# A change to a kernel

A Trainium2 kernel in Tile. Each change is traced through the code before it is run; then its result is given, and at the end why.

## The inputs

From the reference program:

~~~python
D_MODEL = 1024
BATCH = 1
SEQ = 1024
DEPTH = 1
DEC_BATCH = 8
DEC_SEQ = 1
PAST_LEN = 8192
PAGE_SIZE = 128
BRANCH_W = D_MODEL // 2
N_BRANCH = 3
CONV_W = 3
CONV_GROUPS = 8
CHUNK = 128
SGU_HEADS = 8
SGU_HEAD_DIM = BRANCH_W // SGU_HEADS
POOL_WINDOWS = (2, 4, 8, 16)
POOL_GROUPS = len(POOL_WINDOWS)
POOL_GROUP_DIM = BRANCH_W // POOL_GROUPS
POOL_BUF = max(POOL_WINDOWS) - 1
EPS = 1e-6
IN_SIZES = (BRANCH_W, BRANCH_W, BRANCH_W, BRANCH_W,
            BRANCH_W, BRANCH_W, BRANCH_W,
            BRANCH_W, BRANCH_W,
            D_MODEL, D_MODEL, D_MODEL)
IN_COLS = sum(IN_SIZES)
IN_SPLITS = [int(s) for s in np.cumsum(IN_SIZES)[:-1]]
kernel_name = 'hybrid_conv_sgu_pool_decoder_step'
_first_inputs = setup_inputs
_narrow_inputs = setup_inputs
~~~

The reference program's inputs, by name, type and shape:

~~~text
x_prompt: float32 [1, 1024, 1024]
x_sample: float32 [8, 1, 1024]
c_prompt: float32 [1, 1024]
c_sample: float32 [8, 1024]
state_conv: float32 [1, 8, 2, 512]
state_pool: float32 [1, 8, 15, 512]
w_ada: float32 [1, 1024, 3072]
b_ada: float32 [1, 3072]
norm_g: float32 [1, 1024]
w_in: float32 [1, 1024, 7680]
conv_w: float32 [1, 3, 512]
conv_b: float32 [1, 512]
lnv_g: float32 [1, 512]
lnv_b: float32 [1, 512]
sgu_w: float32 [1, 8, 128, 128]
sgu_b: float32 [1, 8, 128]
pool_w: float32 [1, 4, 128, 128]
pool_b: float32 [1, 512]
pool_scale: float32 [1, 512]
w_branch: float32 [1, 3, 512, 1024]
w_out: float32 [1, 1024, 1024]
final_g: float32 [1024]
~~~

## The kernel

This version passes the check below. Parts that the changes do not touch are left out, as marked.

~~~python
from contextlib import ExitStack
import numpy as np
import concourse.bass as bass
import concourse.tile as tile
from concourse import mybir
from concourse._compat import with_exitstack
from concourse.masks import make_identity
F32 = mybir.dt.float32
F32R = mybir.dt.float32r
AF = mybir.ActivationFunctionType
ALU = mybir.AluOpType
AX = mybir.AxisListType
P = 128
D = 1024
W = 512
SEQ = 1024
NS = 8
T = SEQ + NS
CN = 344
NC = T // CN
KD = D // P
KW = W // P
NH = 8
EPS = 1e-6
SLOT = 1040
NSLOT = 47
NG1 = 6
EARLY = 2
HP, HS = SEQ // 2, NS // 2
H = HP + HS
HC = H // 2
GC = ((0, 416, 4), (416, 356, 4), (772, 252, 2), (SEQ, NS, 1))
QC = ((0, 416, 4, None), (416, 360, 4, 96), (776, 256, 2, 252))
OC = ((128, 388, 4), (644, 388, 4), (0, 256, 2))
OE = 128
WIN = (2, 4, 8, 16)
def f32(ap):
    return ap.bitcast(F32)
@with_exitstack
def hybrid_step_kernel(ctx: ExitStack, tc: tile.TileContext, ins, outs):
    nc = tc.nc
    ctx.enter_context(tc.manual_schedule())
    cp = ctx.enter_context(tc.tile_pool(name="const", bufs=1))
    sp = ctx.enter_context(tc.tile_pool(name="slots", bufs=NSLOT))
    sm = ctx.enter_context(tc.tile_pool(name="small", bufs=2))
    pp = ctx.enter_context(tc.tile_pool(name="psum", bufs=8, space=bass.MemoryType.PSUM))
    dp = ctx.enter_context(tc.tile_pool(name="spill", bufs=1, space=bass.MemoryType.DRAM))
    def S(name, cols=SLOT, dt=F32, rows=P):
        return sp.tile([rows, cols], dt, tag="T", name=name)
    def S3(name, a, b, dt=F32):
        return sp.tile([P, a, b], dt, tag="T", name=name)
    def DR(name):
        return dp.tile([P, T], F32, tag=name, name=name)
    def halves(ap):
        return ap.rearrange("p (h t) -> p h t", h=2)
    def samples(ap):
        return halves(ap)[:, :, HP:H]
    def by_half(ap):
        return ap.rearrange("p (h t) -> p h t", h=2)
    def PS(name):
        return pp.tile([P, 512], F32, tag="ps", name=name)
    V, A_, G_, PE, Q = nc.vector, nc.scalar, nc.gpsimd, nc.tensor, nc.sync
    def split(src, hi, lo):
        A_.activation(hi, src, AF.Copy)
        V.tensor_tensor(lo, src, f32(hi), ALU.subtract)
    def newton(r, v, q):
        V.tensor_tensor(q, r, r, ALU.mult)
        V.scalar_tensor_tensor(q, q, -0.5, v, ALU.mult, ALU.mult)
        V.scalar_tensor_tensor(r, q, 1.5, r, ALU.add, ALU.mult)
    def chunk(c):
        return slice(c * CN, (c + 1) * CN)
    pk = cp.tile([P, 8 * 9 + 24 + 16], F32, name="pk")
# ... lines 73 to 77 left out
    ones = cp.tile([P, P], F32, name="ones")
    V.memset(ones, 1.0)
    eps = cp.tile([P, 1], F32, name="eps")
    G_.memset(eps, EPS)
    ident = cp.tile([P, P], F32, name="ident")
    make_identity(nc, ident)
    sel = cp.tile([P, NS], F32, name="sel")
    V.tensor_reduce(sel, ident.rearrange("p (g j) -> p j g", g=4)[:, 0:NS, :], axis=AX.X, op=ALU.add)
    invc = cp.tile([P, 16], F32, name="invc")
    for t in range(16):
        G_.memset(invc[:, t : t + 1], 1.0 / (t + 1))
    sc = cp.tile([P, KD, 32], F32, name="sc")
    V.memset(sc, 0.0)
    warm = cp.tile([P, 1], F32, name="warm")
# ... lines 92 to 94 left out
    b1 = cp.tile([P, KD], F32, name="b1")
    V.tensor_scalar_add(b1, b_ada[:, 8:16], 1.0)
    Ac = cp.tile([P, KD, 9], F32, name="Ac")
    Sc = cp.tile([P, KD, 9], F32, name="Sc")
    gt = cp.tile([P, KD, 9], F32, name="gt")
    hs = cp.tile([P, KD, 32], F32, name="hs")
# ... lines 101 to 104 left out
    xsm = cp.tile([P, KD, NS], F32, name="xsm")
# ... lines 106 to 121 left out
    def load_ada(k):
        t = [S3(f"ada{k}_{h}", 4, 256) for h in range(2)]
        for h in range(2):
            Q.dma_start(t[h], ins["ada"][k, :, 4 * h : 4 * h + 4, :])
        return t
    def load_w1(k):
        t = S(f"w1r{k}", NG1 * P)
        Q.dma_start(t, ins["w1"][k])
        return t
# ... lines 131 to 145 left out
    def add_square(c, k, xk, acc):
        n = QC[c][1]
        if k == 0:
            acc[c] = S(f"sqa{c}", n)
        sq = sm.tile([P, 512], F32, tag="sq", name=f"sq{c}_{k}")[:, :n] if k else acc[c]
        if c == 1:
            A_.activation(sq, xk[k], AF.Square)
        else:
            G_.tensor_tensor(sq, xk[k], xk[k], ALU.mult)
        if k:
            G_.tensor_tensor(acc[c], acc[c], sq, ALU.add)
    def row_sums(ps, sq, n, nb, start, stop):
        bs = n // nb
        for b in range(nb):
            PE.matmul(ps[:bs, b : b + 1], lhsT=sq[:, b * bs : (b + 1) * bs], rhs=ones[:, 0:1], start=start and b == 0,
                      stop=stop, skip_group_check=True)
    def rsqrt_mean(name, ps, n, nb):
        bs = n // nb
        v, r, q = (sm.tile([P, 4], F32, tag=f"rm{i}", name=f"rm{i}{name}")[:bs, :nb] for i in range(3))
        V.tensor_scalar(v, ps[:bs, :nb], 1.0 / D, EPS, ALU.mult, ALU.add)
        A_.activation(r, ps[:bs, :nb], AF.Sqrt, scale=1.0 / D, bias=eps[:bs])
        V.reciprocal(r, r)
        newton(r, v, q)
        dg = S(f"dg{name}", n)
        V.tensor_tensor(dg[:bs].rearrange("p (b t) -> p b t", b=nb),
                        ident[:bs, :bs].rearrange("p (o t) -> p o t", o=1).to_broadcast([bs, nb, bs]),
                        r.rearrange("p (b o) -> p b o", o=1).to_broadcast([bs, nb, bs]), ALU.mult)
        return dg
    def spread(name, dg, n, nb):
        bs = n // nb
        ps = PS(f"sp{name}")
        PE.matmul(ps[:, :n], lhsT=ones[:bs, :], rhs=dg[:bs, :n], start=True, stop=True)
        return ps[:, :n]
    def rstd(c, src):
        n, nb = QC[c][1:3]
        if c:
            ps = PS(f"ss{c}")
            row_sums(ps, src, n, nb, True, True)
            src = ps
        return rsqrt_mean(f"x{c}", src, n, nb)
    def rstd_all(c, dg):
        n, nb = QC[c][1:3]
        ps = spread(f"x{c}", dg, n, nb)
        r = S(f"rB{c}", n)
        A_.activation(r, ps, AF.Copy)
        return r
    def h_norm(c, k):
        m = QC[c][1]
        th = S(f"th{c}_{k}", 2 * m)
        V.tensor_tensor(th[:, :m], xs[c][k], rs_[c], ALU.mult)
        return th
    def h_mod(c, k, th):
        c0, m, _, at_ = QC[c]
        t, h = th[:, :m], th[:, m:]
        if c == 0:
            V.tensor_scalar(h, t, Ac[:, k, 0:1], Sc[:, k, 0:1], ALU.mult, ALU.add)
        else:
            for a, b in ((0, at_), (at_ + HS, m)):
                if a < b:
# ... lines 205 to 211 left out
    def h_lo(c, k, th):
        c0, m = QC[c][:2]
        V.tensor_tensor(hlo[k][:, c0 : c0 + m], th[:, m:], f32(hhi[k][:, c0 : c0 + m]), ALU.subtract)
    def build_h(c, ks):
        th = {}
        n = len(ks)
        for i in range(n + 2):
            if i < n:
                th[i] = h_norm(c, ks[i])
            if 0 <= i - 1 < n:
                h_mod(c, ks[i - 1], th[i - 1])
            if i - 2 >= 0:
                h_lo(c, ks[i - 2], th[i - 2])
    def ada_mm(k, t):
        ps = PS(f"pada{k}")
        for r in range(2):
            for g in range(4):
                kk = 4 * r + g
                PE.matmul(ps[32 * g : 32 * g + 32, :256], lhsT=sc[:, kk, :], rhs=t[r][:, g, :],
                          start=r == 0, stop=r == 1)
        sb = sm.tile([P, 256], F32, tag="adap", name=f"adap{k}")
        A_.activation(sb, ps[:, :256], AF.Copy)
        return sb, ps[:, 256:512]
    def ada_tr(k, sb, ps):
        for h in range(2):
            PE.transpose(ps[:, h * P : (h + 1) * P], sb[:, h * P : (h + 1) * P], ident)
        s = sm.tile([P, 2, 9], F32, tag="adas", name=f"adas{k}")
        V.tensor_reduce(s, ps.rearrange("p (h g j) -> p h j g", h=2, g=4)[:, :, 0:9, :],
                        axis=AX.X, op=ALU.add)
        V.tensor_scalar(Sc[:, k, :], s[:, 0, :], b_ada[:, k : k + 1], None, ALU.add)
        V.tensor_scalar(Ac[:, k, :], s[:, 1, :], b1[:, k : k + 1], norm_g[:, k : k + 1], ALU.add, ALU.mult)
    w1hi, w1lo = [], []
    def split_w1_hi(k):
        w1hi.append(S(f"w1h{k}", NG1 * P, F32R))
        A_.activation(w1hi[k], w1r[k], AF.Copy)
    def split_w1_lo(k):
        w1lo.append(S(f"w1l{k}", NG1 * P, F32R))
        V.tensor_tensor(w1lo[k], w1r.pop(k), f32(w1hi[k]), ALU.subtract)
    def warm_up(n):
        ps = PS("warm") if n else None
        for i in range(n):
            PE.matmul(ps[:, :P], lhsT=ones, rhs=ones, start=True, stop=True)
    warm_up(13)
    x0 = load_x(0)
    Q.dma_start(xsm, ins["xT3"])
    ada = {0: load_ada(0)}
    w1r = {0: load_w1(0)}
# ... lines 259 to 261 left out
    dg0 = rstd(0, ss0)
    sb = {0: ada_mm(0, ada.pop(0))}
    split_w1_hi(0)
    rs_[0] = rstd_all(0, dg0)
    ada_tr(0, *sb[0])
    build_h(0, [0])
    split_w1_lo(0)
    sb[1] = ada_mm(1, ada.pop(1))
    warm_up(5)
    acc1 = [PS(f"g1_{m}") for m in range(NG1)]
    acc_q = {}
    todo = {}
    def at(k, m, f):
        todo.setdefault((k, m), []).append(f)
    slots = [(k, m) for k in range(2, KD) for m in (0, 2, 4)]
    for i in range(KD):
        at(*slots[i + 1], lambda i=i: add_square(1, i, xs[1], acc_q))
        at(5, 3, lambda i=i: add_square(2, i, xs[2], acc_q))
# ... lines 280 to 283 left out
    def mm3(o, k, f, cols, start, stop):
        PE.matmul(o, lhsT=w1hi[k][:, f], rhs=hhi[k][:, cols], start=start, stop=False)
        PE.matmul(o, lhsT=w1hi[k][:, f], rhs=hlo[k][:, cols], start=False, stop=False)
        PE.matmul(o, lhsT=w1lo[k][:, f], rhs=hhi[k][:, cols], start=False, stop=stop)
    for k in range(KD):
        if k + 2 < KD:
# ... lines 290 to 295 left out
        for m in range(NG1):
            f = slice(m * P, (m + 1) * P)
            if m == 0 and k + 1 < KD:
                split_w1_hi(k + 1)
                split_w1_lo(k + 1)
            if m == (k == 0) and k + 1 < KD:
                ada_tr(k + 1, *sb.pop(k + 1))
                build_h(0, [k + 1])
            if m == NG1 // 2:
                if k + 2 < KD:
                    sb[k + 2] = ada_mm(k + 2, ada.pop(k + 2))
            for f_ in todo.get((k, m), ()):
                f_()
            mm3(acc1[m][:, : QC[0][1]], k, f, slice(0, QC[0][1]), k == 0, k == KD - 1)
    jobs = []
    behind = []
    class Job:
        def __init__(self, dma=None, split=None, mm=None, post=None, dur=0.0, ahead=(34.0, 23.0)):
            self.dma, self.split, self.mm, self.post = dma, split, mm, post
            self.dur, self.ahead = dur, ahead
            jobs.append(self)
    def later(cost, f):
        behind.append((cost, f))
    def do_behind(us=None):
        while behind and (us is None or us > 0):
            cost, f = behind.pop(0)
            f()
            if us is not None:
                us -= cost
    def wjob(name, src, parts, kk, rhs, post, share=None, idx=0, ahead=(34.0, 23.0)):
        st = share if share is not None else {}
        def dma():
            if "raw" in st:
                return
            st["raw"] = S(f"{name}r", parts * kk * P)
            Q.dma_start(st["raw"], src)
        def spl():
            if "hi" in st:
                return
            st["hi"] = S(f"{name}h", parts * kk * P, F32R)
            st["lo"] = S(f"{name}l", parts * kk * P, F32R)
            split(st["raw"], st["hi"], st["lo"])
        def mm():
            rhi, rlo = rhs()
            ps = [PS(f"{name}{idx}p{c}") for c in range(NC)]
            for k in range(kk):
                f = slice((idx * kk + k) * P, (idx * kk + k + 1) * P)
                for c in range(NC):
                    PE.matmul(ps[c][:, :CN], lhsT=st["hi"][:, f], rhs=rhi[k][:, chunk(c)], start=k == 0, stop=False)
                for c in range(NC):
                    PE.matmul(ps[c][:, :CN], lhsT=st["hi"][:, f], rhs=rlo[k][:, chunk(c)], start=False, stop=False)
                for c in range(NC):
                    PE.matmul(ps[c][:, :CN], lhsT=st["lo"][:, f], rhs=rhi[k][:, chunk(c)], start=False,
                              stop=k == kk - 1)
            st["ps", idx] = [p[:, :CN] for p in ps]
        Job(dma, spl, mm, lambda: post(st["ps", idx]), dur=kk * NC * 3 * 0.157, ahead=ahead)
    h_ops = lambda: (hhi, hlo)
    n_w = [0]
    def win_job(name, post):
        wjob(name, ins["win"][n_w[0]], 1, KD, h_ops, post)
        n_w[0] += 1
    def evac(dst, ps, func):
        for c in range(NC):
            A_.activation(dst[:, chunk(c)], ps[c], func)
    y_d = {(br, j): DR(f"yd{br}_{j}") for br in range(3) for j in range(KW)}
    sig_d = {(br, m): DR(f"sd{br}_{m}") for br in range(3) for m in range(KD)}
    def finish_y(y, br, j):
        Q.dma_start(y_d[br, j], y)
    tt = {}
    def t_sums(k):
        a, b = S(f"ha{k}", T), S(f"hb{k}", T)
        G_.tensor_tensor(a, f32(hhi[k]), f32(hlo[k]), ALU.add)
        G_.tensor_tensor(b, f32(hhi[k + 4]), f32(hlo[k + 4]), ALU.add)
        if k % 2 == 0:
            tt["f", k // 2] = S3(f"t1f{k}", 2, H)
        t1 = tt["f", k // 2][:, k % 2, :]
        V.tensor_tensor(t1, a[:, H:], a[:, :H], ALU.subtract)
        t3 = b[:, H:]
        V.tensor_tensor(t3, b[:, H:], a[:, H:], ALU.subtract)
        t2 = a[:, :H]
        V.tensor_tensor(t2, t3, a[:, :H], ALU.add)
        t4 = b[:, :H]
        V.tensor_tensor(t4, b[:, :H], t2, ALU.subtract)
        return t3, t2, t4
    def t_split(n, k, t):
        o = tt[n, k] = S3(f"t{n}_{k}", 2, H, F32R)
        split(t, o[:, 0, :], o[:, 1, :])
    def t_jobs(k):
        st = {}
        later(3.0, lambda: st.update(t=t_sums(k)))
        for i, n in enumerate((3, 2, 4)):
            later(0.7, lambda i=i, n=n: t_split(n, k, st["t"][i]))
    def t1_split():
        for k in range(KW):
            split(tt["f", k // 2][:, k % 2, :], hhi[k][:, H:], hlo[k][:, H:])
        del tt["f", 0], tt["f", 1]
    def b_block(n, k, cols):
        if n in ("B11", "T1"):
            c = slice(cols.start + H * (n == "T1"), cols.stop + H * (n == "T1"))
            return hhi[k][:, c], hlo[k][:, c]
        if n in ("B21", "B22"):
            c = slice(cols.start + H * (n == "B22"), cols.stop + H * (n == "B22"))
            return hhi[k + KW][:, c], hlo[k + KW][:, c]
        return tt[n, k][:, 0, cols], tt[n, k][:, 1, cols]
    def pair_jobs(name, n1, n2, post, o1=None, after=None):
        st = {}
        cs = [slice(i * HC, (i + 1) * HC) for i in range(2)]
        def dma():
            for x, n in (("a", n1), ("b", n2)):
                st[x] = S(f"{name}{x}", KD * P)
                Q.dma_start(st[x], ins["win"][n])
        def spl(i, src):
            def f():
                a, b = st["a"], st["b"]
                if i == 1:
                    s = st["s"] = S3(f"{name}s", 2, W)
                    V.tensor_tensor(s[:, 0, :], b[:, :W], b[:, W:], ALU.add)
                    V.tensor_tensor(s[:, 1, :], s[:, 0, :], a[:, :W], ALU.subtract)
                if i == 4:
                    V.tensor_tensor(b[:, :W], a[:, :W], b[:, :W], ALU.subtract)
                if i == 5:
                    V.tensor_tensor(a[:, W:], a[:, W:], st["s"][:, 1, :], ALU.subtract)
                w = st["w", i] = S3(f"{name}w{i}", 2, W, F32R)
                split(src(), w[:, 0, :], w[:, 1, :])
            return f
        def mm(i, bank, blk, start, stop):
            def f():
                w = st["w", i]
                for s in range(2):
                    if start:
                        st[bank, s] = PS(f"{name}{bank}{s}")
                    o = st[bank, s][:, :HC]
                    for k in range(KW):
                        bh, bl = b_block(blk, k, cs[s])
                        f_ = slice(k * P, (k + 1) * P)
                        PE.matmul(o, lhsT=w[:, 0, f_], rhs=bh, start=start and k == 0, stop=False,
                                  skip_group_check=True)
                        PE.matmul(o, lhsT=w[:, 0, f_], rhs=bl, start=False, stop=False, skip_group_check=True)
                        PE.matmul(o, lhsT=w[:, 1, f_], rhs=bh, start=False, stop=stop and k == KW - 1,
                                  skip_group_check=True)
                del st["w", i]
            return f
        def snap(bank, to):
            def f():
                st[to] = S(f"{name}{to}", H)
                for s in range(2):
                    A_.activation(st[to][:, cs[s]], st[bank, s][:, :HC], AF.Copy)
            return f
        def first(half, bank, other):
            def f():
                if "O1" not in st and o1 is None:
                    st["O1"] = S(f"{name}o1", T)
                for s in range(2):
                    ps, x = st[bank, s][:, :HC], st[other][:, cs[s]]
                    if o1 is None:
                        V.tensor_tensor(st["O1"][:, half * H + s * HC : half * H + (s + 1) * HC], ps, x, ALU.add)
                    else:
                        o1(half, s, ps, x)
                    del st[bank, s]
                del st[other]
            return f
        def second():
            st["O2"] = S(f"{name}o2", T)
            for s in range(2):
                V.tensor_tensor(st["O2"][:, H + s * HC : H + (s + 1) * HC], st["B1", s][:, :HC], st["p5"][:, cs[s]],
                                ALU.add)
            del st["p5"]
        def last():
            post(st.pop("O1", None), st.pop("O2"), [st.pop(("B1", s))[:, :HC] for s in range(2)])
            st.clear()
        a = lambda h: (lambda: st["a"][:, h * W : (h + 1) * W])
        b = lambda h: (lambda: st["b"][:, h * W : (h + 1) * W])
        sm_ = lambda h: (lambda: st["s"][:, h, :])
        steps = (
            (a(0), "B1", "B11", True, False, snap("B1", "p1")),
            (sm_(0), "B5", "T1", True, False, snap("B5", "p5")),
            (sm_(1), "B1", 2, False, False, snap("B1", "u2")),
            (a(1), "B2", "B21", True, True, first(0, "B2", "p1")),
            (b(0), "B1", 3, False, False, second),
            (a(1), "B5", "B22", False, True, first(1, "B5", "u2")),
            (b(1), "B1", 4, False, True, last),
        )
        for i, (src, bank, blk, start, stop, do) in enumerate(steps):
            Job(dma if i == 0 else None, spl(i, src), mm(i, bank, blk, start, stop), do, dur=2.85, ahead=(24.0, 6.0))
            if after and i in after:
                after[i]()
    u = [S(f"u{j}", T) for j in range(KW)]
    sgb = [S(f"sgb{j}", T) for j in range(NG1 - KW)]
    def g1_post(c, m, ps):
        c0, n = QC[c][:2]
        if m < KW:
            A_.activation(u[m][:, c0 : c0 + n], ps[:, :n], AF.Gelu_apprx_tanh)
        else:
            A_.activation(sgb[m - KW][:, c0 : c0 + n], ps[:, :n], AF.Silu)
    for m in range(NG1):
        g1_post(0, m, acc1[m])
    def g1_job(c, m0):
        c0, n = QC[c][:2]
        st = {}
        def mm():
            if c == 1:
                if m0 == 2:
                    xs["d2"] = rstd(2, acc_q[2])
                if m0 == 4:
                    rs_[2] = rstd_all(2, xs["d2"])
                    build_h(2, range(KD))
            for m in (m0, m0 + 1):
                st[m] = PS(f"g1_{c}_{m}")
            for k in range(KD):
                for m in (m0, m0 + 1):
                    f = slice(m * P, (m + 1) * P)
                    mm3(st[m][:, :n], k, f, slice(c0, c0 + n), k == 0, k == KD - 1)
        def post():
            for m in (m0, m0 + 1):
                g1_post(c, m, st[m])
            if c == 2 and m0 == 4:
                for j in range(NG1 - KW):
                    later(1.3, lambda j=j: gate_u(j))
        Job(mm=mm, post=post, dur=7.9 if c == 1 else 5.7)
    def gate_u(j):
        V.tensor_tensor(u[j], u[j], sgb[j], ALU.mult)
        sgb[j] = None
    for c in (1, 2):
        for m0 in range(0, NG1, 2):
            g1_job(c, m0)
    bv = {}
    NV = SEQ // P
    vstat = cp.tile([P, NV + 1, 2], F32, name="vstat")
    def bv_dma():
        bv["raw"] = []
        for i in range(4):
            t = S3(f"bvr{i}", 2, W)
            Q.dma_start(t, ins["wbv"][:, 2 * i : 2 * i + 2, :])
            bv["raw"].append(t)
    def bv_split():
        bv["hi"], bv["lo"] = [], []
        for i in range(4):
            bv["hi"].append(S3(f"bvh{i}", 2, W, F32R))
            bv["lo"].append(S3(f"bvl{i}", 2, W, F32R))
            split(bv["raw"][i], bv["hi"][i], bv["lo"][i])
    def bv_dma2():
        bv["g"] = S3("lnv", 2, W)
        Q.dma_start(bv["g"][:, 0, :], ins["lnv_g"].partition_broadcast(P))
        Q.dma_start(bv["g"][:, 1, :], ins["lnv_b"].partition_broadcast(P))
        bv["ws"] = S3("ws", NH, P)
        Q.dma_start(bv["ws"], ins["wsT"])
        G_.affine_select(out=bv["ws"], in_=bv["ws"], pattern=[[0, NH], [1, P]], compare_op=ALU.is_ge,
                         fill=0.0, base=0, channel_multiplier=-1)
        bv["bias"] = S3("sgub", 4, P)
        bv["w00"] = cp.tile([P, 4], F32, name="w00")
        for e in range(2):
            rows = slice(64 * e, 64 * e + 64)
            Q.dma_start(bv["bias"][rows], ins["sgu_b"].rearrange("(g e) t -> e g t", e=2)[e].partition_broadcast(64))
            Q.dma_start(bv["w00"][rows], ins["w00"][e].partition_broadcast(64))
    def bv_job(i):
        st = {}
        c0 = i * P + HS * (i >= NV // 2)
        cols = slice(c0, c0 + P)
        def mm():
            ps = st["ps"] = PS(f"bv{i}")
            for k in range(KD):
                whi, wlo = bv["hi"][k // 2][:, k % 2, :], bv["lo"][k // 2][:, k % 2, :]
                lh, ll = hhi[k][:, cols], hlo[k][:, cols]
                PE.matmul(ps, lhsT=lh, rhs=whi, start=k == 0, stop=False)
                PE.matmul(ps, lhsT=lh, rhs=wlo, start=False, stop=False)
                PE.matmul(ps, lhsT=ll, rhs=whi, start=False, stop=k == KD - 1)
        def post():
            if i % 2 == 0:
                bv["v", i // 2] = S3(f"v{i // 2}", 2, W)
            v_stat(i, bv["v", i // 2][:, i % 2, :], st["ps"], P)
            if i in (3, 7):
                bv["rs", i // 4] = v_rsqrt(i - 3, 4, P)
            if i >= 4:
                v_norm_t(i - 4)
        Job({0: bv_dma2, 2: lambda: small_dma()}.get(i), None, mm, post, dur=5.6, ahead=(6.0, 6.0))
    def v_stat(i, v, ps, n):
        A_.activation(v, ps, AF.Gelu_apprx_tanh)
        b6 = sm.tile([P, 6], F32, tag="bn", name=f"bn{i}")
        V.bn_stats(b6[:n], v)
        V.bn_aggr(vstat[:n, i, :], b6[:n])
    def v_rsqrt(i0, m, n):
        va, rs, q = (sm.tile([P, 4], F32, tag=f"vn{j}", name=f"vn{j}_{i0}")[:n, :m] for j in range(3))
        V.tensor_scalar(va, vstat[:n, i0 : i0 + m, 1], EPS, None, ALU.add)
        A_.activation(rs, va, AF.Sqrt)
        V.reciprocal(rs, rs)
        newton(rs, va, q)
        return rs
    def v_norm(i, v, rs, n):
        V.tensor_scalar(v, v, vstat[:n, i, 0:1], rs, ALU.subtract, ALU.mult)
        V.tensor_tensor(v, v, bv["g"][:n, 0, :], ALU.mult)
        V.tensor_tensor(v, v, bv["g"][:n, 1, :], ALU.add)
    def v_norm_t(i):
        v_norm(i, bv["v", i // 2][:, i % 2, :], bv["rs", i // 4][:, i % 4 : i % 4 + 1], P)
        if i == NV - 1:
            Q.dma_start(outs["v_p"], bv["v", 3][:, 1, :])
    def bvs_mm():
        ps = PS("bvs")
        for r in range(2):
            for g in range(4):
                kk = 4 * r + g
                PE.matmul(ps[32 * g : 32 * g + 32, :], lhsT=hs[:, kk, :], rhs=bv["raw"][kk // 2][:, kk % 2, :],
                          start=r == 0, stop=r == 1)
        bv["vp"] = S("vp", W)
        A_.activation(bv["vp"], ps, AF.Copy)
        bv["raw"] = None
    def bvs_sum():
        bv["ps"] = PS("bvs2")
        PE.matmul(bv["ps"][:NS], lhsT=sel, rhs=bv["vp"], start=True, stop=True)
    def bvs_post():
        bv["vs"] = S("vs", W)[:NS]
        v_stat(NV, bv["vs"], bv["ps"][:NS], NS)
        v_norm(NV, bv["vs"], v_rsqrt(NV, 1, NS), NS)
        Q.dma_start(outs["v_s"], bv["vs"])
    def sgu_job(g):
        st = {}
        def mm():
            for hf in range(2):
                ps = st[hf] = PS(f"mix{g}_{hf}")
                for c in range(4):
                    ch = 4 * hf + c
                    for e in range(2):
                        v = bv["v", ch // 2][:, ch % 2, g * P + 64 * e : g * P + 64 * e + 64]
                        PE.matmul(ps[64 * e : 64 * e + 64, c * P : (c + 1) * P], lhsT=v,
                                  rhs=bv["ws"][:, 2 * g + e, :], start=True, stop=True)
            st["s"] = PS(f"vsT{g}")
            PE.transpose(st["s"][:, :NS], bv["vs"][:, g * P : (g + 1) * P], ident[:NS, :NS])
        def post():
            for hf in range(2):
                m = S(f"mixb{g}_{hf}", 512)
                V.tensor_tensor(m.rearrange("p (c t) -> p c t", c=4), st[hf].rearrange("p (c t) -> p c t", c=4),
                                bv["bias"][:, g : g + 1, :].to_broadcast([P, 4, P]), ALU.add)
                cols = slice(H * hf, H * hf + HP)
                V.tensor_tensor(u[g][:, cols], u[g][:, cols], m, ALU.mult)
            m = sm.tile([P, NS], F32, tag="mixs", name=f"mixs{g}")
            V.tensor_scalar(m, st["s"][:, :NS], bv["w00"][:, g : g + 1], bv["bias"][:, g, 0:1], ALU.mult, ALU.add)
            V.tensor_tensor(samples(u[g]), samples(u[g]), by_half(m), ALU.mult)
            if g < NG1 - KW:
                finish_y(u[g], 1, g)
                u[g] = None
        Job(None, None, mm, post, dur=1.9)
    def bg_job(j):
        def post(ps):
            sgb.append(S(f"sgb{j}", T))
            evac(sgb[j], ps, AF.Silu)
        win_job(f"bg{j}", post)
    def y_b(j):
        gate_u(j)
        finish_y(u[j], 1, j)
        u[j] = None
    pk2 = cp.tile([P, 24], F32, name="pk2")
    stc = cp.tile([P, 4, NS, 2], F32, name="stc")
    stp = cp.tile([P, 4, NS, 15], F32, name="stp")
    cnew_p = cp.tile([P, 4, 2], F32, name="cnew_p")
    cnew_s = cp.tile([P, 4, NS, 2], F32, name="cnew_s")
    pnew_p = cp.tile([P, 4, 15], F32, name="pnew_p")
    pnew_s = cp.tile([P, 4, NS, 15], F32, name="pnew_s")
    conv_w = lambda j, t: pk2[:, 3 * j + t : 3 * j + t + 1]
    conv_b = pk2[:, 12:16]
    pool_b = pk2[:, 16:20]
    pool_s = pk2[:, 20:24]
    def small_dma():
        Q.dma_start(pk2, ins["pk2"])
        Q.dma_start(stc, ins["stc"])
        Q.dma_start(stp, ins["stp"])
        V.tensor_copy(cnew_s[:, :, :, 0], stc[:, :, :, 1])
        V.tensor_copy(pnew_s[:, :, :, 0:14], stp[:, :, :, 1:15])
    def a_pairs(j, n):
        st = {}
# ... lines 664 to 669 left out
            def keep():
                V.tensor_copy(cnew_p[:, j, :], z[:, H + HP - 2 : H + HP])
                V.tensor_copy(cnew_s[:, j, :, 1].rearrange("p (h t) -> p h t", h=2), samples(z))
                st["cv"] = S(f"cv{j}", T)
                V.tensor_scalar(st["cv"], z, conv_w(j, 2), conv_b[:, j : j + 1], ALU.mult, ALU.add)
            def tap(t, s):
                cv = st["cv"]
                zh, ch = halves(z), halves(cv)
                V.scalar_tensor_tensor(ch[:, :, s:HP], zh[:, :, 0 : HP - s], conv_w(j, t), ch[:, :, s:HP], ALU.mult,
                                       ALU.add)
                V.scalar_tensor_tensor(cv[:, H : H + s], z[:, HP - s : HP], conv_w(j, t), cv[:, H : H + s], ALU.mult,
                                       ALU.add)
                V.scalar_tensor_tensor(samples(cv), by_half(stc[:, j, :, t]), conv_w(j, t), samples(cv), ALU.mult,
                                       ALU.add)
# ... lines 684 to 686 left out
        def post_g(ab, ag, ps):
# ... lines 688 to 690 left out
            def gate():
                V.tensor_tensor(ab, ab, st.pop("cv"), ALU.mult)
            def keep():
                V.tensor_tensor(ab, ab, ag, ALU.mult)
                finish_y(ab, 0, j)
                if j == KW - 1:
                    Q.dma_start(outs["conv_p"], cnew_p)
                    Q.dma_start(outs["conv_s"], cnew_s)
# ... lines 699 to 701 left out
    def c_pair(g, n):
        st = {}
        w = WIN[g]
        def o1(half, s, ps, x):
            if "xc" not in st:
                st["xc"] = S(f"xc{g}")
                G_.memset(st["xc"][:, 0:16], 0.0)
                st["xs"] = sm.tile([P, NS], F32, tag="xs", name=f"xs{g}")
            m = HC - HS * s
            c0 = 16 + HP * half + HC * s
            V.tensor_tensor(st["xc"][:, c0 : c0 + m], ps[:, :m], x[:, :m], ALU.add)
            if s:
                V.tensor_tensor(st["xs"][:, HS * half : HS * half + HS], ps[:, m:], x[:, m:], ALU.add)
        def post(_, cg, ps):
            for i in range(2):
                A_.activation(cg[:, i * HC : (i + 1) * HC], ps[i], AF.Silu)
            A_.activation(cg[:, H:], cg[:, H:], AF.Silu)
            st["sg"] = cg
            xc, xs_ = st["xc"], st["xs"]
            box = {"s": xc, "sh": 1}
            def keep():
                V.tensor_copy(pnew_p[:, g, :], xc[:, 16 + SEQ - 15 : 16 + SEQ])
                V.tensor_copy(pnew_s[:, g, :, 14], xs_)
            def double():
                s, sh = box["s"], box["sh"]
                n = S(f"s{g}_{sh}")
                lo = 2 * sh - 1
                V.tensor_tensor(n[:, lo:SLOT], s[:, lo:SLOT], s[:, lo - sh : SLOT - sh], ALU.add)
                box["s"], box["sh"] = n, 2 * sh
            def mean():
                s = box.pop("s")
                pm = st["pm"] = S(f"pm{g}", T)
                V.scalar_tensor_tensor(halves(pm)[:, :, 0:HP], by_half(s[:, 16:SLOT]), 1.0 / w, by_half(xc[:, 16:SLOT]),
                                       ALU.mult, ALU.subtract)
                V.tensor_tensor(pm[:, 0 : w - 1], s[:, 16 : 15 + w], invc[:, 0 : w - 1], ALU.mult)
                V.tensor_tensor(pm[:, 0 : w - 1], pm[:, 0 : w - 1], xc[:, 16 : 15 + w], ALU.subtract)
            def mean_s():
                rd = sm.tile([P, NS], F32, tag="rd", name=f"rd{g}")
                V.tensor_reduce(rd, stp[:, g, :, 16 - w : 15], axis=AX.X, op=ALU.add)
                V.tensor_tensor(rd, rd, xs_, ALU.add)
                V.scalar_tensor_tensor(samples(st["pm"]), by_half(rd), 1.0 / w, by_half(xs_), ALU.mult, ALU.subtract)
                st.pop("xc")
            def split_pm():
                st["hi"] = S(f"pmh{g}", T, F32R)
                st["lo"] = S(f"pml{g}", T, F32R)
                split(st.pop("pm"), st["hi"], st["lo"])
            later(0.3, keep)
            for _ in range(g + 1):
                later(1.3, double)
            later(1.5, mean)
            later(0.5, mean_s)
            later(1.3, split_pm)
        def post_p(ps):
            y = S(f"yc{g}", T)
            for c in range(NC):
                V.tensor_scalar(y[:, chunk(c)], ps[c], pool_b[:, g : g + 1], pool_s[:, g : g + 1], ALU.add, ALU.mult)
            def keep():
                V.tensor_tensor(y, y, st.pop("sg"), ALU.mult)
                finish_y(y, 2, g)
                if g == KW - 1:
                    Q.dma_start(outs["pool_p"], pnew_p)
                    Q.dma_start(outs["pool_s"], pnew_s)
            later(1.3, keep)
        def rhs():
            while "hi" not in st:
                behind.pop(0)[1]()
            return [st["hi"]], [st["lo"]]
        return (f"cx{g}", n, n + 1, post, o1), post_p, rhs
    acc = {}
    mhi, mlo = {}, {}
    def split_merged(m):
        mhi[m] = S(f"mh{m}", T, F32R)
        mlo[m] = S(f"ml{m}", T, F32R)
        split(acc.pop(m), mhi[m], mlo[m])
    def gate_pair(br, i, n):
        def post(g0, g1, ps):
            for c in range(2):
                A_.activation(g1[:, c * HC : (c + 1) * HC], ps[c], AF.Sigmoid)
            A_.activation(g1[:, H:], g1[:, H:], AF.Sigmoid)
            A_.activation(g0, g0, AF.Sigmoid)
            Q.dma_start(sig_d[br, 2 * i], g0)
            Q.dma_start(sig_d[br, 2 * i + 1], g1)
        return f"g{br}_{i}", n, n + 1, post
    yhi, ylo = {}, {}
    def merge_jobs(n, br):
        share = {}
        ys = {}
        def y_dma():
            do_behind()
            for j in range(KW):
                ys[j] = S(f"yr{br}_{j}", T)
                Q.dma_start(ys[j], y_d[br, j])
        def y_split():
            for j in range(KW):
                yhi[br, j] = S(f"yh{br}_{j}", T, F32R)
                ylo[br, j] = S(f"yl{br}_{j}", T, F32R)
                split(ys.pop(j), yhi[br, j], ylo[br, j])
        Job(y_dma, y_split, ahead=(20.0, 8.0))
        for m in range(KD):
            st = {}
            def s_dma(st=st, m=m):
                st["s"] = S(f"sig{br}_{m}", T)
                Q.dma_start(st["s"], sig_d[br, m])
            def post_p(ps, st=st, m=m):
                s = st.pop("s")
                if n == 0:
                    a = acc[m] = S(f"acc{m}", T)
                    for c in range(NC):
                        V.tensor_tensor(a[:, chunk(c)], ps[c], s[:, chunk(c)], ALU.mult)
                else:
                    for c in range(NC):
                        V.tensor_tensor(s[:, chunk(c)], ps[c], s[:, chunk(c)], ALU.mult)
                    V.tensor_tensor(acc[m], acc[m], s, ALU.add)
                if n == 2 and m < EARLY:
                    split_merged(m)
            if m % 2 == 0:
                share = {}
            Job(s_dma, ahead=(11.0, 0.0))
            wjob(f"p{br}_{m // 2}", ins["wbr"][br, m // 2], 2, KW,
                 lambda: ([yhi[br, j] for j in range(KW)], [ylo[br, j] for j in range(KW)]),
                 post_p, share, m % 2, ahead=(14.0, 9.0))
    def gate_job(b):
        st = {}
        def dma():
            st["raw"] = [S3(f"gr{b}_{i}", 2, 512) for i in range(4)]
            for i in range(4):
                Q.dma_start(st["raw"][i], ins["ada_g"][:, 2 * i : 2 * i + 2, 512 * b : 512 * b + 512])
        def mm():
            ps = PS(f"pg{b}")
            for r in range(2):
                for g in range(4):
                    kk = 4 * r + g
                    PE.matmul(ps[32 * g : 32 * g + 32, :], lhsT=sc[:, kk, :], rhs=st["raw"][kk // 2][:, kk % 2, :],
                              start=r == 0, stop=r == 1)
            st["p"] = S(f"gp{b}", 512)
            A_.activation(st["p"], ps, AF.Copy)
            st["raw"] = None
        def mm2():
            ps = PS(f"pgt{b}")
            for i in range(4):
                PE.transpose(ps[:, i * P : (i + 1) * P], st["p"][:, i * P : (i + 1) * P], ident)
            s = sm.tile([P, 4, 9], F32, tag="gs", name=f"gs{b}")
            V.tensor_reduce(s, ps.rearrange("p (f g j) -> p f j g", f=4, g=4)[:, :, 0:9, :], axis=AX.X, op=ALU.add)
            bg = b_ada[:, 16 + 4 * b : 20 + 4 * b].rearrange("p (f o) -> p f o", o=1)
            V.tensor_tensor(gt[:, 4 * b : 4 * b + 4, :], s, bg.to_broadcast([P, 4, 9]), ALU.add)
        Job(dma=dma, mm=mm, dur=2.0, ahead=(12.0, 0.0))
        return lambda: Job(mm=mm2, dur=0.5)
    Job(bv_dma, bv_split, bvs_mm, dur=2.0, ahead=(12.0, 6.0))
    for i in range(NV):
        bv_job(i)
    jobs[-3].post, p_ = (lambda p=jobs[-3].post: (p(), t_jobs(0))), None
    bg_job(NG1 - KW)
    jobs[-1].post = lambda p=jobs[-1].post: (v_norm_t(4), v_norm_t(5), v_norm_t(6), v_norm_t(7), p(), t_jobs(1))
    Job(mm=bvs_sum, post=bvs_post, dur=1.0)
    bg_job(NG1 - KW + 1)
    jobs[-1].post = lambda p=jobs[-1].post: (p(), t_jobs(2), t_jobs(3))
    for g in range(KW):
        sgu_job(g)
        if g >= NG1 - KW:
            jobs[-1].post = lambda p=jobs[-1].post, g=g: (p(), later(1.3, lambda: y_b(g)))
    Job(mm=lambda: t1_split())
    n_w[0] = NG1 - KW
    pairs = []
    for j in range(KW):
        pairs += [(x, None) for x in a_pairs(j, 2 + 4 * j)]
    cj = [c_pair(g, 34 + 2 * g) for g in range(KW)]
    gates = [gate_pair(1, i, 18 + 2 * i) for i in range(KW)] + [gate_pair(0, i, 26 + 2 * i) for i in range(KW)]
    gates += [gate_pair(2, i, 42 + 2 * i) for i in range(KW)]
    pw = {}
    for g in range(KW):
        pairs.append((cj[g][0], None))
        def pw_job(g=g):
            wjob("pw", ins["pw"], 4, 1, cj[g][2], cj[g][1], pw, g, ahead=(14.0, 6.0))
        pairs.append((gates.pop(0), {4: pw_job}))
    pairs += [(x, None) for x in gates]
    for args, after in pairs:
        pair_jobs(*args, after=after)
    merge_jobs(0, 1)
    g2 = [gate_job(0)]
    g2.append(gate_job(1))
    merge_jobs(1, 0)
    for f in g2:
        f()
    merge_jobs(2, 2)
    wo_h, wo_l, xr, oacc = {}, {}, {}, {}
    def split_part(m, cols):
        split(acc[m][:, cols], mhi[m][:, cols], mlo[m][:, cols])
    def split_first(m):
        if m >= EARLY:
            mhi[m] = S(f"mh{m}", T, F32R)
            mlo[m] = S(f"ml{m}", T, F32R)
            split_part(m, slice(0, H))
    def split_rest(m):
        if m >= EARLY:
            split_part(m, slice(H, T))
            del acc[m]
    def o_mm3(o, f, k, cols, start, stop):
        w = slice(f * P, (f + 1) * P)
        PE.matmul(o, lhsT=wo_h[k][:, w], rhs=cols(mhi[k]), start=start, stop=False)
        PE.matmul(o, lhsT=wo_h[k][:, w], rhs=cols(mlo[k]), start=False, stop=False)
        PE.matmul(o, lhsT=wo_l[k][:, w], rhs=cols(mhi[k]), start=False, stop=stop)
    def o_cols(c, ap):
        if c < len(OC) - 1:
            return ap[:, OC[c][0] : OC[c][0] + OC[c][1]]
        return halves(ap)[:, :, 0:OE]
    def o_like(c, ap):
        return ap if c < len(OC) - 1 else by_half(ap)
    def o_job(k):
        st = {}
        def dma():
            st["raw"] = S(f"wor{k}", D)
            Q.dma_start(st["raw"], ins["wo"][k])
        def spl():
            wo_h[k] = S(f"woh{k}", D, F32R)
            wo_l[k] = S(f"wol{k}", D, F32R)
            split(st.pop("raw"), wo_h[k], wo_l[k])
            if k == 1:
                split_first(EARLY)
        def mm():
            if k + EARLY + 1 < KD:
                split_first(k + EARLY + 1)
            for f in range(KD):
                if k == 0:
                    oacc[f] = PS(f"o0_{f}")
                o_mm3(oacc[f][:, : OC[0][1]], f, k, lambda x: o_cols(0, x), k == 0, k == KD - 1)
        def post():
            for f in (2 * k - 4, 2 * k - 3):
                if 0 <= f < KD:
                    xr[f] = S(f"xr{f}", T)
                    Q.dma_start(halves(xr[f])[:, :, 0:HP], by_half(ins["xf"][f, :, 0:SEQ]))
                    Q.dma_start(samples(xr[f]), by_half(ins["xf"][f, :, SEQ:T]))
            split_rest(k)
        Job(dma, spl, mm, post, dur=4.3, ahead=(16.0, 9.5))
    for k in range(KD):
        o_job(k)
    at_us = [0.0]
    for j in jobs:
        at_us.append(at_us[-1] + j.dur)
    ahead = {"dma": 0, "split": 0}
    def run_ahead(i, what, n):
        while ahead[what] < len(jobs):
            j = ahead[what]
            if j > i and at_us[j] - at_us[i] > jobs[j].ahead[n]:
                return
            ahead[what] += 1
            if f := getattr(jobs[j], what):
                f()
    for i, job in enumerate(jobs):
        run_ahead(i, "dma", 0)
        run_ahead(i, "split", 1)
        if job.mm:
            job.mm()
        do_behind(0.45 * job.dur)
        if job.post:
            job.post()
    ssq, yz = {}, {}
    def o_post(c, f, ps):
        n = OC[c][1]
        x = o_cols(c, xr[f])
        ps = o_like(c, ps)
        if c < len(OC) - 1:
            m = n - HS
            V.scalar_tensor_tensor(x[:, :m], ps[:, :m], gt[:, f, 0:1], x[:, :m], ALU.mult, ALU.add)
            t = sm.tile([P, HS], F32, tag="gx", name=f"gx{f}")
            V.tensor_tensor(t, ps[:, m:n], gt[:, f, 1 + HS * c : 1 + HS * c + HS], ALU.mult)
            V.tensor_tensor(x[:, m:], x[:, m:], t, ALU.add)
        else:
            V.scalar_tensor_tensor(x, ps, gt[:, f, 0:1], x, ALU.mult, ALU.add)
        if c == len(OC) - 1 and f in (4, 5):
            yz[f] = S(f"yz{f}", n)
            G_.tensor_scalar(o_like(c, yz[f]), x, final_g[:, f : f + 1], None, ALU.mult)
        if f == 0:
            ssq[c] = S(f"ssq{c}", n)
            A_.activation(o_like(c, ssq[c]), x, AF.Square)
        else:
            sq = sm.tile([P, 512], F32, tag="sq", name=f"osq{c}_{f}")[:, :n]
            A_.activation(o_like(c, sq), x, AF.Square)
            if f < KD - 1:
                V.tensor_tensor(ssq[c], ssq[c], sq, ALU.add)
            else:
                ssq[c] = ssq[c], sq
    def o_norm(c):
        c0, n, nb = OC[c]
        ps = PS(f"ss_o{c}")
        row_sums(ps, ssq[c][0], n, nb, True, False)
        row_sums(ps, ssq[c][1], n, nb, False, True)
        ssq[c] = rsqrt_mean(f"o{c}", ps, n, nb)
    def o_out(c):
        c0, n, nb = OC[c]
        r = spread(f"o{c}", ssq.pop(c), n, nb)
        if c < len(OC) - 1:
            t0 = c0 - HS * c
# ... lines 994 to 1001 left out
        for f0 in (0, 2, 4, 6):
            yo = S3(f"yo{f0}", 2, n)
            for f in range(f0, f0 + 2):
                y = yo[:, f - f0, :]
                if f in yz:
                    G_.tensor_tensor(y, yz[f], rc, ALU.mult)
                else:
                    V.scalar_tensor_tensor(by_half(y), o_cols(c, xr[f]), final_g[:, f : f + 1], by_half(rc), ALU.mult,
                                           ALU.mult)
# ... lines 1011 to 1013 left out
    for f in range(KD):
        o_post(0, f, oacc.pop(f))
    for c in range(1, len(OC)):
        n = OC[c][1]
# ... lines 1018 to 1028 left out
def kernel(x_prompt, x_sample, c_prompt, c_sample, state_conv, state_pool, w_ada, b_ada, norm_g, w_in, conv_w,
# ... lines 1030 to 1040 left out
    def cols(v):
        return v.reshape(-1, P).T
# ... lines 1043 to 1045 left out
    def tiles(c0, n):
        return wk[:, :, c0 : c0 + n * P].reshape(KD, P, n, P).transpose(2, 1, 0, 3)
    off = {n: 512 * i for i, n in enumerate(("ab", "ac", "ah", "ag", "bu", "bv", "bg", "cx", "cg"))}
    off |= {"ma": 4608, "mb": 5632, "mc": 6656}
    t = {n: tiles(off[n], 4) for n in ("ab", "ac", "ah", "ag", "bg", "cx", "cg")}
    t |= {n: tiles(off[n], 8) for n in ("ma", "mb", "mc")}
    order = [t["bg"][j] for j in range(NG1 - KW, KW)]
    for j in range(KW):
        order += [t["ac"][j], t["ah"][j], t["ab"][j], t["ag"][j]]
# ... lines 1055 to 1060 left out
    arrays = {
# ... lines 1062 to 1068 left out
        "w1": np.concatenate([wk[:, :, off["bu"] : off["bu"] + W],
                              wk[:, :, off["bg"] : off["bg"] + NG1 * P - W]], 2),
        "win": np.stack(order).reshape(len(order), P, KD * P),
        "wbv": wk[:, :, off["bv"] : off["bv"] + W].transpose(1, 0, 2),
        "wbr": w_branch.reshape(3, KW, P, 4, 2, P).transpose(0, 3, 2, 4, 1, 5).reshape(3, 4, P, 2 * KW * P),
# ... lines 1074 to 1081 left out
    }
    arrays |= {f"xT{i}": xk[c0 : c0 + n].transpose(2, 1, 0) for i, (c0, n, _) in enumerate(GC)}
    arrays = {f"in_{n}": asc(a) for n, a in arrays.items()}
    shapes = {"y": (KD, P, T), "conv_p": (P, 4, 2), "conv_s": (P, 4, NS, 2), "pool_p": (P, 4, 15),
              "pool_s": (P, 4, NS, 15), "v_p": (P, W), "v_s": (NS, W)}
    nc = _bacc.Bacc("TRN2", target_bir_lowering=False, num_devices=1)
    ins = {n[3:]: nc.dram_tensor(n, a.shape, mybir.dt.from_np(a.dtype), kind="ExternalInput").ap()
           for n, a in arrays.items()}
    outs = {n: nc.dram_tensor(f"out_{n}", s, F32, kind="ExternalOutput").ap() for n, s in shapes.items()}
    with tile.TileContext(nc) as tc:
        hybrid_step_kernel(tc, ins, outs)
    r = _run(nc, [arrays], core_ids=[0]).results[0]
    r = {n: r[f"out_{n}"] for n in shapes}
# ... lines 1095 to 1106 left out
~~~

## The check

Each version is built for the chip and then run in the instruction-level simulator with its race detector on. The run must end, and the outputs must be finite and agree with the reference within bounds. A version can fail by a data race, a semaphore race, a deadlock, NaN or inf, wrong values, a read of memory that it has not written, or a refusal by the build. The simulator fills memory that was never written with NaN and refuses most reads of bytes that still belong to an earlier tile. Tile gives a tile its slot at its first write; tiles of one tag take their slots in the order in which the code first writes them, while other ready work may be reordered; a deadlock over slots is found when the kernel is built. The race detector takes semaphore waits and drains, with what follows from them, as order. Queue order serves between TensorE's matmuls and transposes, except in the row-tile case below; on another engine it does not order a compute instruction's write after an earlier compute instruction's read, whatever the distance. It also counts as data races, when nothing orders them, two engines on one PSUM bank and 32-partition quadrant, reads included; two matmuls from different row tiles of one tiling mode into one bank and quadrant; and two Pool instructions in which different Q7 cores both read or both write the same 16 partitions, the cores being counted from each operand's start partition. A wait on an engine's compute instruction covers its earlier compute instructions. Most reads of SBUF or PSUM bytes last written under another tensor's name are refused, padding included.

## Change 1, to the kernel above

~~~diff
--- before.py
+++ after.py
@@ -351,8 +351,8 @@
         Job(dma, spl, mm, lambda: post(st["ps", idx]), dur=kk * NC * 3 * 0.157, ahead=ahead)
     h_ops = lambda: (hhi, hlo)
     n_w = [0]
-    def win_job(name, post):
-        wjob(name, ins["win"][n_w[0]], 1, KD, h_ops, post)
+    def win_job(name, post, ahead):
+        wjob(name, ins["win"][n_w[0]], 1, KD, h_ops, post, ahead=ahead)
         n_w[0] += 1
     def evac(dst, ps, func):
         for c in range(NC):
@@ -397,30 +397,30 @@
             c = slice(cols.start + H * (n == "B22"), cols.stop + H * (n == "B22"))
             return hhi[k + KW][:, c], hlo[k + KW][:, c]
         return tt[n, k][:, 0, cols], tt[n, k][:, 1, cols]
-    def pair_jobs(name, n1, n2, post, o1=None, after=None):
+    def pair_jobs(name, n1, n2, post, o1=None, after=None, early_b21=False):
         st = {}
         cs = [slice(i * HC, (i + 1) * HC) for i in range(2)]
         def dma():
             for x, n in (("a", n1), ("b", n2)):
                 st[x] = S(f"{name}{x}", KD * P)
                 Q.dma_start(st[x], ins["win"][n])
-        def spl(i, src):
+        def spl(blk, src):
             def f():
                 a, b = st["a"], st["b"]
-                if i == 1:
+                if blk == "T1":
                     s = st["s"] = S3(f"{name}s", 2, W)
                     V.tensor_tensor(s[:, 0, :], b[:, :W], b[:, W:], ALU.add)
                     V.tensor_tensor(s[:, 1, :], s[:, 0, :], a[:, :W], ALU.subtract)
-                if i == 4:
+                if blk == 3:
                     V.tensor_tensor(b[:, :W], a[:, :W], b[:, :W], ALU.subtract)
-                if i == 5:
+                if blk == "B22":
                     V.tensor_tensor(a[:, W:], a[:, W:], st["s"][:, 1, :], ALU.subtract)
-                w = st["w", i] = S3(f"{name}w{i}", 2, W, F32R)
+                w = st["w", blk] = S3(f"{name}w{blk}", 2, W, F32R)
                 split(src(), w[:, 0, :], w[:, 1, :])
             return f
-        def mm(i, bank, blk, start, stop):
+        def mm(bank, blk, start, stop):
             def f():
-                w = st["w", i]
+                w = st["w", blk]
                 for s in range(2):
                     if start:
                         st[bank, s] = PS(f"{name}{bank}{s}")
@@ -433,7 +433,7 @@
                         PE.matmul(o, lhsT=w[:, 0, f_], rhs=bl, start=False, stop=False, skip_group_check=True)
                         PE.matmul(o, lhsT=w[:, 1, f_], rhs=bh, start=False, stop=stop and k == KW - 1,
                                   skip_group_check=True)
-                del st["w", i]
+                del st["w", blk]
             return f
         def snap(bank, to):
             def f():
@@ -466,7 +466,7 @@
         a = lambda h: (lambda: st["a"][:, h * W : (h + 1) * W])
         b = lambda h: (lambda: st["b"][:, h * W : (h + 1) * W])
         sm_ = lambda h: (lambda: st["s"][:, h, :])
-        steps = (
+        steps = [
             (a(0), "B1", "B11", True, False, snap("B1", "p1")),
             (sm_(0), "B5", "T1", True, False, snap("B5", "p5")),
             (sm_(1), "B1", 2, False, False, snap("B1", "u2")),
@@ -474,9 +474,11 @@
             (b(0), "B1", 3, False, False, second),
             (a(1), "B5", "B22", False, True, first(1, "B5", "u2")),
             (b(1), "B1", 4, False, True, last),
-        )
+        ]
+        if early_b21:
+            steps.insert(1, steps.pop(3))
         for i, (src, bank, blk, start, stop, do) in enumerate(steps):
-            Job(dma if i == 0 else None, spl(i, src), mm(i, bank, blk, start, stop), do, dur=2.85, ahead=(24.0, 6.0))
+            Job(dma if i == 0 else None, spl(blk, src), mm(bank, blk, start, stop), do, dur=2.85, ahead=(24.0, 6.0))
             if after and i in after:
                 after[i]()
     u = [S(f"u{j}", T) for j in range(KW)]
@@ -637,7 +639,7 @@
         def post(ps):
             sgb.append(S(f"sgb{j}", T))
             evac(sgb[j], ps, AF.Silu)
-        win_job(f"bg{j}", post)
+        win_job(f"bg{j}", post, ahead=(18.0, 12.0))
     def y_b(j):
         gate_u(j)
         finish_y(u[j], 1, j)
@@ -816,10 +818,10 @@
                     split_merged(m)
             if m % 2 == 0:
                 share = {}
-            Job(s_dma, ahead=(11.0, 0.0))
+            Job(s_dma, ahead=(17.0, 0.0))
             wjob(f"p{br}_{m // 2}", ins["wbr"][br, m // 2], 2, KW,
                  lambda: ([yhi[br, j] for j in range(KW)], [ylo[br, j] for j in range(KW)]),
-                 post_p, share, m % 2, ahead=(14.0, 9.0))
+                 post_p, share, m % 2, ahead=(18.0, 12.0))
     def gate_job(b):
         st = {}
         def dma():
@@ -872,10 +874,11 @@
         pairs.append((cj[g][0], None))
         def pw_job(g=g):
             wjob("pw", ins["pw"], 4, 1, cj[g][2], cj[g][1], pw, g, ahead=(14.0, 6.0))
-        pairs.append((gates.pop(0), {4: pw_job}))
+        pairs.append((gates.pop(0), None))
+        pairs.append((gates.pop(0), {0: pw_job}))
     pairs += [(x, None) for x in gates]
-    for args, after in pairs:
-        pair_jobs(*args, after=after)
+    for i, (args, after) in enumerate(pairs):
+        pair_jobs(*args, after=after, early_b21=i == 0)
     merge_jobs(0, 1)
     g2 = [gate_job(0)]
     g2.append(gate_job(1))
@@ -938,13 +941,19 @@
     for j in jobs:
         at_us.append(at_us[-1] + j.dur)
     ahead = {"dma": 0, "split": 0}
-    def run_ahead(i, what, n):
+    def run_ahead(i, what, n, upto=None):
         while ahead[what] < len(jobs):
             j = ahead[what]
-            if j > i and at_us[j] - at_us[i] > jobs[j].ahead[n]:
+            f = getattr(jobs[j], what)
+            if upto is not None:
+                if j > upto:
+                    return
+            elif f and j > i and at_us[j] - at_us[i] > jobs[j].ahead[n]:
                 return
             ahead[what] += 1
-            if f := getattr(jobs[j], what):
+            if f:
+                if what == "split":
+                    run_ahead(i, "dma", 0, j)
                 f()
     for i, job in enumerate(jobs):
         run_ahead(i, "dma", 0)
~~~

### Trace

1. The diff, in order.
- `win_job` gains `ahead`, passed on to `wjob`. Its only printed caller is `bg_job`.
- `pair_jobs`: weight tiles are keyed `st["w", blk]` instead of `st["w", i]`, the in-place weight edits test `blk`, `steps` becomes a list, and `early_b21` moves the B21 step to position 1. It touches the slot tag "T" and banks B1, B2, B5.
- `bg_job`: ahead (34, 23) becomes (18, 12).
- Merge: `s_dma` 11 becomes 17, `wjob` (14, 9) becomes (18, 12).
- `pairs`: two gate pairs follow each cx pair, with `pw_job` after step 0 of the second.
- `run_ahead`: jobs without the function no longer stop the pointer, and a split first forces the DMAs up to its job.

2. Are the new keys distinct and the weight edits in the right order? The blks are "B11", "T1", 2, "B21", 3, "B22", 4: seven values, and none collides with ("B1", s). In the old table i=1 is T1, i=4 is 3 and i=5 is B22, so the three edits stay with the same steps. The dtypes and the F32R split are unchanged.

3. Does early B21 read the proper weights? The pair 0 order is B11, B21, T1, 2, 3, B22, 4. B21's source is `a(1)`, that is `a[:, W:]`, which only the B22 split edits, later. T1 forms `b[:, :W] + b[:, W:]` and subtracts `a[:, :W]`; `b[:, :W]` is edited at 3, later. `a(0)`, used at B11, is edited nowhere. Step 2 takes `sm_(1)`, written at T1, now two positions earlier than 3. The values are identical.

4. Does B21's post find its operands? `first(0, "B2", "p1")` reads `st["p1"]`, which step 0's `snap("B1", "p1")` makes just before. It creates O1, and half 1 finds it in `st`. `u2` is snapped after step 2, when B1 holds B11 plus 2; B21 adds nothing to B1. B5 starts at T1 and closes at B22, as before. B2 starts and stops inside its own step. No accumulation group changes, and each is in its own bank, so no `first_mm` clears another group's bits (the Trainium skill's PSUM page gives the zero region as one bank).

5. Which data does B21 read? `b_block("B21")` gives `hhi[k + KW]`, columns 0..H. `t1_split` rewrites only `hhi[k][:, H:]` for k in 0..3, and `t_sums` reads `hhi[k+4]` without writing it. So B21 may come before T1. It merely puts one step between `t1_split` and T1.

6. PSUM with the moved pw: after step 0 of the second gate pair, B1 holds 2 banks and pw takes 3, in all 5 of 8. T1 then takes 2, in all 7. Earlier, after step 4, B1 and B5 held 4 plus 3. B2 two steps later wants 2 more: 9 unless pw's three are out. `post_p` evacuates them with V right after pw's mm in code order, and needs only the slot of `yc{g}`. No bank waits on B2's own consumer.

7. Does pw have its right operand? `rhs()` pops `behind` until "hi" exists. The chain for g=3 costs 0.3+4*1.3+1.5+0.5+1.3 = 8.8. Between cx and pw there are 8 steps giving 8*0.45*2.85 = 10.3, so it is normally done; if not, it is forced. `cj[g][2]` is evaluated for the same g by the default argument.

8. Gates: 12 in the list, 4 trips popping two leaves 4. Order br 1 (4), br 0 (4), br 2 (4). `pairs += gates` runs the last four, which are br 2. Are all `sig_d` written before their read in code? Merge 0 reads br 1, written in the first four gate pairs; br 2 is read by merge 2, more than 90 µs after the last pair. `y_d[2, 3]` is stored through `later(keep)` after the last pw, then four gate pairs follow, and `y_dma` calls `do_behind()` anyway. Its printed window 20 is not altered. No unwritten DRAM is read.

9. Can the forced DMA come too early? The nested call stops at `j > upto`, where upto is the job being split, and shares the counter, so no DMA runs twice. A merge wjob split is behind `y_split` (8.0) in pointer order, so at most DMAs within 12 µs are forced. In the printed order DMA windows exceed split windows, so forcing rarely acts. The nested call does not recurse further, since what is "dma".

10. Skipping empty jobs, early phase. Starts: bv jobs 42.8 to 82.0, bg2 87.6, bvs_sum 98.9, bg3 99.9, sgu 111.2, pair 0 118.8. Previously bv7's window of 6 held the DMA pointer until 76.4. Now bg2's load goes out at 70.8 (16.8 ahead). Its split is at 76.4, as before. bg3's load moves from 76.4 to 82.0, its split from 82.0 to 98.9. Live at 70.8: h 16, u 4, bv hi/lo 8, g/ws/bias 3, v 3, raw 1 = 35. At 82.0, with t tiles and v 4, bg3's two split tiles are now absent. The peak falls.

11. Slots in the c phase: h 16 and t 12 make 28, pw hi/lo 2, pair a, b, s, three weights and about four partials 10, next a, b 2, chain xc, sg, s, n 4: 46 of 47, an estimate. If one more is wanted, does it deadlock? The blocked first write waits on a weight tile of the step already split; its PE matmul needs no later slot and releases it. After the chain, hi, lo, sg hold 3 for longer, below the chain's 4.

12. Slots at the pairs/merge join (M = merge start). At M-19.95 y raws 4; M-14.25 s0 and p0 raw; M-8.55 s1; M-5.7 eight y split tiles and p0 hi/lo. At M-14.25: T1's `hhi[0..3]` are used up, so h 8, t 12, pair about 9, old gate stores 2, prefetch 6 = 37. At M-5.7: h 8, t 4, pair about 8, prefetch 17 = 37. Fits.

13. Merge 0 to 1: at job m=7, acc 8, y 8, weights 2, s 1, gate raws 8, y raws 4, next s 2, raw 1 = 34. When gate 0 starts: acc 8, gate raw 8, y up to 12, s and weights about 6 = 34, gp 1. Merge 2's end, at m=7: acc 6, early splits 4, y 8, current 3, o0 hi/lo 2, two raws = 25. `split_first(EARLY)` inside o1's split: o1 is 9.95 ahead at m=7, over 9.5, so it runs at o0, after `acc[2]` is final. Closed by the unchanged window.

14. Engines and races: no new instruction or operand kind appears. Queues only see another order, and Tile derives the waits from code order. a_pairs is partly left out; its tuple's use in `pair_jobs` keeps the same signature, `early_b21` being a keyword.

15. Forecast: no fault followed from any step. The riskiest new access is B21's early reading of `a[:, W:]` and p1, closed by `if blk == "B22"` coming later and by `snap("B1", "p1")` in step 0. The residual risk is a slot deadlock from the c phase's estimate of 46. The version should pass.

Verdict before the run: it passes the check (chance of passing: 87 in 100).

### Result

The version passed the check.

## Why change 1 passed

A near version deadlocked:

~~~text
DeadlockException: Deadlock detected!
Tile th2_2_979 (needed by I-980, InstTensorTensor from kernel.py::195) is waiting for a slot of tag 'T' of pool 'slots' (bufs=47); all of that tag's slots are held by bvr0_840, bvr1_842, bvr2_844, bvr3_846, hhi0_114, hhi1_115, hhi2_116, hhi3_117, hhi4_118, hhi5_119, hhi6_120, hhi7_121, hlo0_122, hlo1_123, hlo2_124, hlo3_125, hlo4_126, hlo5_127, hlo6_128, hlo7_129, rB2_968, sgb0_824, sgb1_825, th2_0_970, th2_1_972, u0_820, u1_821, u2_822, u3_823, w1h0_231, w1h1_279, w1h2_337, w1h3_395, w1h4_450, w1h5_509, w1h6_574, w1h7_657, w1l0_248, w1l1_281, w1l2_339, w1l3_397, w1l4_452, w1l5_511, w1l6_576,  [cut]
[cut]
~~~

From that version to this one:

~~~diff
--- before.py
+++ after.py
@@ -352,6 +352,6 @@
     h_ops = lambda: (hhi, hlo)
     n_w = [0]
-    def win_job(name, post):
-        wjob(name, ins["win"][n_w[0]], 1, KD, h_ops, post)
+    def win_job(name, post, ahead):
+        wjob(name, ins["win"][n_w[0]], 1, KD, h_ops, post, ahead=ahead)
         n_w[0] += 1
     def evac(dst, ps, func):
@@ -640,5 +640,5 @@
             sgb.append(S(f"sgb{j}", T))
             evac(sgb[j], ps, AF.Silu)
-        win_job(f"bg{j}", post)
+        win_job(f"bg{j}", post, ahead=(18.0, 12.0))
     def y_b(j):
         gate_u(j)
@@ -942,14 +942,17 @@
         at_us.append(at_us[-1] + j.dur)
     ahead = {"dma": 0, "split": 0}
-    def run_ahead(i, what, n):
+    def run_ahead(i, what, n, upto=None):
         while ahead[what] < len(jobs):
             j = ahead[what]
             f = getattr(jobs[j], what)
-            if f and j > i and at_us[j] - at_us[i] > jobs[j].ahead[n]:
+            if upto is not None:
+                if j > upto:
+                    return
+            elif f and j > i and at_us[j] - at_us[i] > jobs[j].ahead[n]:
                 return
-            if what == "split":
-                run_ahead(j, "dma", 0)
             ahead[what] += 1
             if f:
+                if what == "split":
+                    run_ahead(i, "dma", 0, j)
                 f()
     for i, job in enumerate(jobs):
~~~

The deadlock is in `build_h(2, range(KD))`, run inside `g1_job(1, 4)` while all the `w1h`, `w1l`, `hhi` and `hlo` tiles hold slots. The near version called `run_ahead(j, "dma", 0)` for each job its split pointer passed, so DMA windows were measured from `j`. At job 0 the pointer runs over the six g1 jobs, which have no split. From the fifth, at 29.4, `bv_dma` at 40.8 lies 11.4 ahead, inside its window of 12. So `bvr0` to `bvr3` took four slots before `build_h(2)`, and their readers, `bv_split` and `bvs_mm`, come later in code. The message lists those four among the holders while `th2_2` waits for a slot.

This version calls `run_ahead(i, "dma", 0, j)` only under `if f:`, after the split window has been tested from `i`. `bv_dma` then goes out at job 4 (29.4, 11.4 ahead), after `build_h(2)` at job 2. The rule of 47 slots per tag comes from the code and the message. The `win_job` window does not explain this deadlock: the DMA pointer stopped at `bv_dma2`, 7.7 ahead of the sixth g1 job (35.1) against 6.

On a chip. No chip run of this version is shown, and a pass in the simulator leaves that open.

The trace in hindsight. Steps 9 and 11 bore the slot risk. Step 9 read the `upto` stop rightly but did not ask from which job the windows run. Step 10 began the early phase at the bv jobs, so no step tested `bv_dma` against `build_h(2)`, where the near version deadlocked. Step 15 named early B21 as the riskiest access instead.

Step 8 is false in "more than 90 µs after the last pair": merge 2 starts about 95.4 after it, but its first `s_dma` is issued with merge 1's m=6 job, about 83.1 after. The order it drew still holds.

Step 10's 35 live slots at 70.8 leave out `vp`, which is written in `bvs_mm` and read in `bvs_sum` at 98.9, so the count is 36, still under 47. Step 5 is inexact twice: `t1_split` also rewrites `hlo[k][:, H:]`, and B11 already stood between `t1_split` and T1, so early B21 puts a second step there. B21 reads only `hhi` and `hlo` of `k + KW`, so its conclusion holds.

Step 11 rested on an estimate of 46 and a guess that a blocked write would be released; the pass settles that no slot deadlock arises. Step 14 relied on partly omitted `a_pairs`.

To carry over. When a prefetch scheduler over a fixed slot pool is changed, find from which job each window is measured and whether empty jobs trigger it, then recount live slots at the fullest point before the prefetched tiles' readers.
